# A change to a kernel

A Trainium2 kernel in Tile. Each change is traced through the code before it is run; then its result is given, and at the end why.

## The reference

~~~python
import jax, jax.numpy as jnp
from jax import lax
import numpy as np
D_MODEL = 1024
BATCH = 1
SEQ = 1024
DEPTH = 1
CTX_LEN = 256
GRID_W = 64
D_MIX = 1024
HEAD_DIM = 64
N_Q_HEADS = 8
N_KV_HEADS = 2
Q_PER_KV = N_Q_HEADS // N_KV_HEADS
D_ATTN = N_Q_HEADS * HEAD_DIM
D_KV = N_KV_HEADS * HEAD_DIM
N_GM_GROUPS = 8
GM_GROUP_DIM = 64
D_GM = N_GM_GROUPS * GM_GROUP_DIM
CHUNK = 128
Q_BLOCK = 128
D_IN = D_ATTN + 2 * D_KV + 2 * D_GM
ROPE_THETA = 10000.0
N_EXPERTS = 16
CAPACITY_FACTOR = 2
EXPERT_FF = 2048
EPS = 1e-6
kernel_name = "hybrid_gqa_gmlp_ecmoe_dit_layer"
def rmsnorm(x, g):
    xf = x.astype(jnp.float32)
    y = xf * lax.rsqrt(jnp.mean(xf * xf, axis=-1, keepdims=True) + EPS)
    return (y * g.astype(jnp.float32)).astype(x.dtype)
def adaln(cvec, w_mod, b_mod):
    m = jax.nn.silu(cvec) @ w_mod + b_mod
    return jnp.split(m, 6, axis=-1)
def axial_rope(row, col):
    n_freq = HEAD_DIM // 4
    inv = ROPE_THETA ** (-jnp.arange(n_freq, dtype=jnp.float32) / n_freq)
    ang = jnp.concatenate([row[:, None].astype(jnp.float32) * inv,
                           col[:, None].astype(jnp.float32) * inv], axis=-1)
    return jnp.cos(ang), jnp.sin(ang)
def apply_rope(x, cos, sin):
    shape = (cos.shape[0],) + (1,) * (x.ndim - 3) + (cos.shape[-1],)
    cos = cos.reshape(shape).astype(x.dtype)
    sin = sin.reshape(shape).astype(x.dtype)
    x1, x2 = jnp.split(x, 2, axis=-1)
    return jnp.concatenate([x1 * cos - x2 * sin, x1 * sin + x2 * cos], axis=-1)
def modulate(x, g, shift, scale):
    return rmsnorm(x, g) * (1 + scale) + shift
def split_in_proj(w_in):
    return jnp.split(w_in, [D_ATTN, D_ATTN + 2 * D_KV], axis=1)
def queries(h, w_q, q_gain):
    b, n = h.shape[:2]
    return rmsnorm((h @ w_q).reshape(b, n, N_KV_HEADS, Q_PER_KV, HEAD_DIM), q_gain)
def keys_values(h, w_kv, k_gain):
    b, n = h.shape[:2]
    k, v = jnp.split(h @ w_kv, 2, axis=-1)
    k = rmsnorm(k.reshape(b, n, N_KV_HEADS, HEAD_DIM), k_gain)
    return k, v.reshape(b, n, N_KV_HEADS, HEAD_DIM)
def gqa_attend(q, k, v):
    b, nq = q.shape[:2]
    scale = HEAD_DIM ** -0.5
    def block(qb):
        s = jnp.einsum('bqkgd,bskd->bkgqs', qb, k).astype(jnp.float32) * scale
        p = jax.nn.softmax(s, axis=-1).astype(v.dtype)
        return jnp.einsum('bkgqs,bskd->bqkgd', p, v)
    nb = nq // Q_BLOCK
    qb = jnp.moveaxis(q.reshape(b, nb, Q_BLOCK, N_KV_HEADS, Q_PER_KV, HEAD_DIM), 1, 0)
    o = lax.map(block, qb)
    return jnp.moveaxis(o, 0, 1).reshape(b, nq, D_ATTN)
def spatial_gating(h, w_gm, v_gain, w_s, b_s):
    b, n = h.shape[:2]
    u, vv = jnp.split(jax.nn.gelu(h @ w_gm, approximate=False), 2, axis=-1)
    vv = rmsnorm(vv, v_gain).reshape(b, n // CHUNK, CHUNK, N_GM_GROUPS, GM_GROUP_DIM)
    mixed = jnp.einsum('gij,bcjgd->bcigd', w_s, vv) + b_s.T[:, :, None]
    return u * mixed.reshape(b, n, D_GM)
def expert_choice_ffn(h, w_router, w1, w3, w2):
    n, d = h.shape[1], h.shape[2]
    cap = CAPACITY_FACTOR * n // N_EXPERTS
    aff = jax.nn.softmax((h @ w_router).astype(jnp.float32), axis=-1)
    gate, idx = lax.top_k(jnp.swapaxes(aff, 1, 2), cap)
    xe = jax.vmap(lambda hb, ib: hb[ib])(h, idx)
    hid = jax.nn.silu(jnp.einsum('becd,edf->becf', xe, w1)) * jnp.einsum('becd,edf->becf', xe, w3)
    ye = jnp.einsum('becf,efd->becd', hid, w2) * gate[..., None].astype(h.dtype)
    def scatter(yb, ib):
        return jnp.zeros((n, d), h.dtype).at[ib.reshape(-1)].add(yb.reshape(-1, d))
    return jax.vmap(scatter)(ye, idx)
def hybrid_layer(xl, xc, c, c_ctx, cos, sin, w_mod, b_mod, g_mix, g_ffn, w_in, q_gain, k_gain,
                 v_gain, w_s, b_s, w_out, w_router, w1, w3, w2, update_ctx):
    sh1, sc1, gt1, sh2, sc2, gt2 = [m[:, None, :] for m in adaln(c, w_mod, b_mod)]
    csh1, csc1, cgt1, csh2, csc2, cgt2 = adaln(c_ctx, w_mod, b_mod)
    w_q, w_kv, w_gm = split_in_proj(w_in)
    hl = modulate(xl, g_mix, sh1, sc1)
    hc = modulate(xc, g_mix, csh1, csc1)
    kc, vc = keys_values(hc, w_kv, k_gain)
    ql = apply_rope(queries(hl, w_q, q_gain), cos, sin)
    kl, vl = keys_values(hl, w_kv, k_gain)
    kl = apply_rope(kl, cos, sin)
    k_all = jnp.concatenate([kl, kc], axis=1)
    v_all = jnp.concatenate([vl, vc], axis=1)
    mix_l = jnp.concatenate([gqa_attend(ql, k_all, v_all),
                             spatial_gating(hl, w_gm, v_gain, w_s, b_s)], axis=-1)
    xl_new = xl + gt1 * (mix_l @ w_out)
    xl_new = xl_new + gt2 * expert_choice_ffn(modulate(xl_new, g_ffn, sh2, sc2), w_router, w1, w3, w2)
    if update_ctx:
        qc = queries(hc, w_q, q_gain)
        mix_c = jnp.concatenate([gqa_attend(qc, kc, vc),
                                 spatial_gating(hc, w_gm, v_gain, w_s, b_s)], axis=-1)
        xc = xc + cgt1 * (mix_c @ w_out)
        xc = xc + cgt2 * expert_choice_ffn(modulate(xc, g_ffn, csh2, csc2), w_router, w1, w3, w2)
    return xl_new, xc
def setup_inputs(seed: int = 0) -> dict:
    key = jax.random.key(seed)
    ks = jax.random.split(key, 21)
    f32 = jnp.float32
    L = DEPTH
    def nrm(k, shape, s):
        return jax.random.normal(k, shape, f32) * s
    return {
        "x": nrm(ks[0], (BATCH, SEQ, D_MODEL), 1.0),
        "c": nrm(ks[1], (BATCH, D_MODEL), 1.0),
        "ctx": nrm(ks[2], (BATCH, CTX_LEN, D_MODEL), 1.0),
        "c_ctx": nrm(ks[3], (D_MODEL,), 1.0),
        "w_mod": nrm(ks[4], (L, D_MODEL, 6 * D_MODEL), D_MODEL ** -0.5),
        "b_mod": nrm(ks[5], (L, 6 * D_MODEL), 0.02),
        "g_mix": 1.0 + nrm(ks[6], (L, D_MODEL), 0.02),
        "g_ffn": 1.0 + nrm(ks[7], (L, D_MODEL), 0.02),
        "w_in": nrm(ks[8], (L, D_MODEL, D_IN), D_MODEL ** -0.5),
        "q_gain": 1.0 + nrm(ks[9], (L, HEAD_DIM), 0.02),
        "k_gain": 1.0 + nrm(ks[10], (L, HEAD_DIM), 0.02),
        "v_gain": 1.0 + nrm(ks[11], (L, D_GM), 0.02),
        "w_s": nrm(ks[12], (L, N_GM_GROUPS, CHUNK, CHUNK), CHUNK ** -0.5),
        "b_s": 1.0 + nrm(ks[13], (L, N_GM_GROUPS, CHUNK), 0.02),
        "w_out": nrm(ks[14], (L, D_MIX, D_MODEL), D_MIX ** -0.5),
        "w_router": nrm(ks[15], (L, D_MODEL, N_EXPERTS), D_MODEL ** -0.5),
        "w1": nrm(ks[16], (L, N_EXPERTS, D_MODEL, EXPERT_FF), D_MODEL ** -0.5),
        "w3": nrm(ks[17], (L, N_EXPERTS, D_MODEL, EXPERT_FF), D_MODEL ** -0.5),
        "w2": nrm(ks[18], (L, N_EXPERTS, EXPERT_FF, D_MODEL), EXPERT_FF ** -0.5),
        "g_final": 1.0 + nrm(ks[19], (D_MODEL,), 0.02),
    }
def reference(x, c, ctx, c_ctx, w_mod, b_mod, g_mix, g_ffn, w_in, q_gain, k_gain, v_gain,
              w_s, b_s, w_out, w_router, w1, w3, w2, g_final):
    n_lat = x.shape[1]
    rows = n_lat // GRID_W
    row = jnp.repeat(jnp.arange(rows), GRID_W)
    col = jnp.tile(jnp.arange(GRID_W), rows)
    cos, sin = axial_rope(row, col)
    xl, xc = x, ctx
    for layer in range(DEPTH):
        xl, xc = hybrid_layer(xl, xc, c, c_ctx, cos, sin, w_mod[layer], b_mod[layer], g_mix[layer],
                              g_ffn[layer], w_in[layer], q_gain[layer], k_gain[layer], v_gain[layer],
                              w_s[layer], b_s[layer], w_out[layer], w_router[layer], w1[layer],
                              w3[layer], w2[layer], update_ctx=layer + 1 < DEPTH)
    return rmsnorm(xl, g_final)
_drawn_inputs = setup_inputs
def setup_inputs(seed=0):
    import zlib
    import numpy as np
    out = dict(_drawn_inputs(seed))
    spreads = {}
    factors = {'ctx': 4.481,
     'g_mix': 2.947,
     'g_ffn': 2.778,
     'q_gain': 8.0,
     'k_gain': 8.0,
     'v_gain': 4.111,
     'b_s': 3.405,
     'g_final': 2.832}
    for name, (base, spread) in spreads.items():
        noise = np.random.default_rng([zlib.crc32(name.encode()), seed]).standard_normal(out[name].shape)
        drawn = base * np.exp(spread * noise) if base else spread * noise
        out[name] = __import__('jax').numpy.asarray(drawn.astype(out[name].dtype))
    for name, factor in factors.items():
        out[name] = (out[name] * factor).astype(out[name].dtype)
    return out
~~~

## The kernel

This version passes the check below. Parts that the changes do not touch are left out, as marked.

~~~python
from contextlib import ExitStack
from itertools import chain, cycle
import concourse.bass as bass
import concourse.tile as tile
from concourse import mybir
from concourse._compat import with_exitstack
F32 = mybir.dt.float32
F32R = mybir.dt.float32r
BF = mybir.dt.bfloat16
I32 = mybir.dt.int32
AF = mybir.ActivationFunctionType
OP = mybir.AluOpType
AX = mybir.AxisListType
PSUM = bass.MemoryType.PSUM
P = 128
D = 1024
S = 1024
CTX = 256
NT = S // P
NC = CTX // P
NK = NT + NC
DJ = D // P
HD = 64
NQ = 8
NKV = 2
QPK = NQ // NKV
NE = 16
CAP = 128
FF = 2048
EPS = 1e-6
BIG = 4096.0
def rows(ap, r0, nr, c0, nc_):
    w = ap.shape[-1]
    return bass.AP(tensor=ap.tensor, offset=ap.offset + r0 * w + c0,
                   ap=[[w, P], [P * w, nr // P], [1, nc_]])
def bcast(ap, n):
    return bass.AP(tensor=ap.tensor, offset=ap.offset, ap=[[0, P], [1, n]])
@with_exitstack
def layer(ctx: ExitStack, tc: tile.TileContext, a, out, dbg=None):
    nc = tc.nc
    dbg = dbg or {}
    def pool(name, bufs=1, side=None, **kw):
        return tc.alloc_tile_pool(name=name, bufs=bufs, side=side, reuse_waits="tile", **kw)
# ... lines 44 to 48 left out
    def w_pair():
        return [[whl.tile([P, 2, 512], F32R, name=n) for n in ("whi", "wlo")] for _ in range(2)]
    def w_part(pair, jj):
        return [w[:, jj % 2, :] for w in pair[jj // 2]]
    ident = consts.tile([P, P], F32, name="ident")
    nc.gpsimd.memset(ident, 1.0)
    nc.gpsimd.affine_select(out=ident, in_=ident, compare_op=OP.is_equal, fill=0.0, base=0,
                            pattern=[[-1, P]], channel_multiplier=1)
    sel4 = consts.tile([4, 2], F32, name="sel4")
    nc.vector.tensor_add(sel4, ident[:4, 0:2], ident[:4, 2:4])
    mhalf = consts.tile([P, 20], F32, name="mhalf")
    nc.vector.memset(mhalf, -0.5)
    junk = consts.tile([P, 1], F32, name="junk")
    onec = consts.tile([P, 1], F32, name="onec")
    nc.vector.memset(onec, 1.0)
    def rsqrt_mean(dst, ss, n, w):
        nc.vector.tensor_scalar(dst, ss, 1.0 / n, EPS, op0=OP.mult, op1=OP.add)
        nc.gpsimd.tensor_tensor(dst, dst, mhalf[:, :w], op=OP.pow)
    NV = 32 + 48 + 8
    colv = consts.tile([P, NV], F32, name="colv")
    csil = consts.tile([P, DJ, 2], F32, name="csil")
    c4 = consts.tile([P, DJ, 4], F32R, name="c4")
    modc = consts.tile([P, 16, 2], F32, name="modc")
    modl = consts.tile([P, 32], F32, name="modl")
    B1, B2 = modc[:, 0:8, :], modl[:, 8:16]
    G1 = consts.tile([P, DJ, 2], F32, name="G1")
    G2 = consts.tile([P, DJ], F32, name="G2")
    wr = consts.tile([P, DJ, NE], F32, name="wr")
    brow = consts.tile([P, NE], F32, name="brow")
    affs = consts.tile([P, NT, NE], F32, name="affs")
    gate = consts.tile([P, NE], F32, name="gate")
    idx = consts.tile([P, NE], I32, name="idx")
    mixp = pool("mixp")
    HA = [mixp.tile([P, 2, DJ, P], F32R, name=f"H{i}") for i in range(2)]
    gms = pool("gms")
    def gm_tile(dt):
        return gms.tile([P, 4096], dt, name="gm")
    kvp = pool("kvp")
    K1 = kvp.tile([P, NKV, NK * P], F32R, name="K1")
    V = kvp.tile([P, NK * NKV, HD], F32, name="V")
    cosG, sinG = (kvp.tile([P, NT, 2, 32], F32, name=n) for n in ("cosG", "sinG"))
    QD = [kvp.tile([P, NQ, 2, HD], F32, name="qd")]
    pa = pool("pa", 1)
    HL = [kvp.tile([P, 4, DJ, P], F32R, name="HL0")]
    def h1_tiles(dt):
        return [kvp.tile([P, 4, DJ, P], dt, name=n) for n in ("HL1", "HH1")]
    def h_part(w, t):
        return (HA[t // 2][:, t % 2] if t < 4 else HH1[:, t - 4]) if w == 0 else HL[t // 4][:, t % 4]
    psA = pool("psA", 1, space=PSUM)
    xs = pool("xs", 1, side="right")
    mS = tc.manual_schedule()
    mS.__enter__()
    vecs = xs.tile([NV, P], F32, name="vecs")
# ... lines 102 to 104 left out
    pv = psA.tile([P, 512], F32, name="tp", bufs=3)
# ... lines 106 to 108 left out
    nc.vector.tensor_sub(c4[:, :, 2:4], csil, c4[:, :, 0:2].bitcast(F32))
    def split_to(hi, lo, src, eng=None):
        nc.scalar.copy(hi, src)
        (eng or nc.vector).tensor_tensor(lo, src, hi.bitcast(F32), op=OP.subtract)
    XS = {}
    gm4 = gm_tile(F32)
    def x_load(kt):
        XS[kt] = gm4[:, (kt - 4) * D:(kt - 3) * D] if 4 <= kt < 8 else xs.tile(
            [P, D], F32, name="x", bufs=4)
        nc.sync.dma_start(XS[kt], a["x"][kt * P:(kt + 1) * P, :] if kt < NT else
                          a["ctx"][(kt - NT) * P:(kt - NT + 1) * P, :])
    def x_prep(kt):
        x = XS[kt]
        jk = xs.tile([P, D], BF, name="jk")
        r = xs.tile([P, 1], F32, name="r", bufs=3)
        nc.scalar.activation(jk, x, AF.Square, accum_out=r)
        rsqrt_mean(r, r, D, 1)
        yield
        nc.vector.tensor_scalar(x, x, r, None, op0=OP.mult)
        yield
    def x_steps(kts):
        gs = [x_prep(kt) for kt in kts]
        next(gs[0])
        for g, g2 in zip(gs, gs[1:] + [iter(())]):
            next(g2, None)
            yield
            next(g)
            yield
    def modulate(g, n, j):
        i = 1 if g == 2 else 0
        pt = psA.tile([P, 512], F32, name="tp", bufs=3)[:, :n * P]
        for t in range(n):
            nc.tensor.transpose(pt[:, t * P:(t + 1) * P], XS[g * 4 + t][:, j * P:(j + 1) * P], ident)
        h = xs.tile([P, 512], F32, name="h", bufs=2)[:, :n * P]
        pv, hv = (w.rearrange("p (t c) -> p t c", t=n) for w in (pt, h))
        parts = [(slice(0, 2), HA[0]), (slice(2, 4), HA[1])] if g == 0 else [(slice(0, n), HH1 if g == 1 else HHC)]
        for t, hi in parts:
            nc.scalar.activation(hi[:, :, j, :], pv[:, t], AF.Identity, scale=G1[:, j, i:i + 1], bias=B1[:, j, i:i + 1])
        nc.vector.tensor_scalar(h, pt, G1[:, j, i:i + 1], B1[:, j, i:i + 1], op0=OP.mult, op1=OP.add)
        for t, hi in parts:
            nc.vector.tensor_sub(HL[g][:, t, j, :], hv[:, t], hi[:, :, j, :].bitcast(F32))
    def kv_group(g, side, steps):
        n = 2 if g == 2 else 4
        ps = [psA.tile([P, 512], F32, name="pj", bufs=4) for _ in range(n)]
        modulate(g, n, 0)
        modulate(g, n, 1)
        if g == 0:
            split_to(*wkv2, rkv[:, 2:4, :])
        for j in range(DJ):
            if j + 2 < DJ:
                modulate(g, n, j + 2)
            for t in range(n):
                hh = (HHC[:, t] if g == 2 else h_part(0, g * 4 + t))[:, j, :]
                hl = HL[g][:, t, j, :]
                nc.tensor.matmul(ps[t][:, :256], hh, wkv[j // 4][0][:, j % 4, :], start=(j == 0), stop=False)
                nc.tensor.matmul(ps[t][:, :256], hh, wkv[j // 4][1][:, j % 4, :], start=False, stop=False)
                nc.tensor.matmul(ps[t][:, :256], hl, wkv[j // 4][0][:, j % 4, :], start=False, stop=(j == DJ - 1))
            for _ in range(steps):
                next(side, None)
        for t in range(n):
            kt = g * 4 + t
            nc.scalar.copy(kraw[:, kt], ps[t][:, :128].rearrange("p (g d) -> p g d", g=NKV))
            nc.scalar.copy(V[:, kt * NKV:(kt + 1) * NKV], ps[t][:, 128:256].rearrange("p (g d) -> p g d", g=NKV))
    pm1 = psA.tile([P, 512], F32, name="pk", bufs=1)[:, :32].rearrange("p (b i) -> p b i", i=2)
    wraw = [rawp.tile([P, 4, 512], F32, name="raw") for _ in range(2)]
# ... lines 174 to 176 left out
    wraw += [rawp.tile([P, 4, 512], F32, name="raw") for _ in range(2)]
    CB = (2, 3, 0, 1)
    def mod_load(n):
        nc.sync.dma_start(wraw[n], rows(a["w_mod"], n % 2 * 512, 512, CB[n // 2] * 512, 512))
    def mod_rows(n):
        jh = n % 2
        if jh == 0:
            XS["pr"] = psA.tile([P, 512], F32, name="pj", bufs=4)
# ... lines 185 to 189 left out
        for jj in range(4):
# ... lines 191 to 194 left out
            nc.tensor.matmul(pr[:4, :], c4[:, j, :], wh, start=(j == 0), stop=False)
            nc.tensor.matmul(pr[:4, :], c4[:, j, :], wl, start=False, stop=(j == DJ - 1))
    def mod_columns(n, pr):
        mr = xs.tile([P, 512], F32, name="h", bufs=2)[:4]
        nc.vector.tensor_copy(mr, pr[:4, :])
        for b in range(4):
            nc.tensor.matmul(pm1[:, CB[n] * 4 + b, :], mr[:, b * P:(b + 1) * P], sel4, start=True, stop=True)
# ... lines 202 to 210 left out
    for n in range(8):
        mod_rows(n)
        if n == 2:
            pv = psA.tile([P, 512], F32, name="tp", bufs=3)
            nc.tensor.transpose(pv[:, :NV], vecs, ident[:NV, :NV])
            nc.vector.tensor_copy(colv, pv[:, :NV])
            gmixc, gffnc, bmodc, bsc = colv[:, 16:24], colv[:, 24:32], colv[:, 32:80], colv[:, 80:88]
        if n % 2 == 0 and n:
            mod_columns(n // 2 - 1, pr)
        pr = XS["pr"]
# ... lines 221 to 227 left out
    wkv = w_pair()
    xst = x_steps(range(4))
    next(xst)
    mod_columns(3, pr)
    for _ in range(2):
        next(xst)
    nc.vector.tensor_tensor(modc, pm1, bmodc[:, :16].unsqueeze(2).to_broadcast([P, 16, 2]), op=OP.add)
    nc.vector.scalar_tensor_tensor(G1, modc[:, 8:16, :], 1.0, gmixc.unsqueeze(2).to_broadcast([P, DJ, 2]),
                                   op0=OP.add, op1=OP.mult)
    for _ in xst:
# ... lines 238 to 240 left out
    wraw = [rawp.tile([P, 4, 512], F32, name="raw") for _ in range(2)]
# ... lines 242 to 244 left out
    def w_steps():
        for jh in range(2):
            for jj in range(4):
                split_to(*w_part(wb[jh], jj), wraw[jh][:, jj, :], nc.gpsimd)
                yield
    wkv2 = wkv[1]
    wkv = [[w.rearrange("p a b -> p (a b)").rearrange("p (j c) -> p j c", j=4) for w in h] for h in wkv]
    cosT, sinT = (pa.tile([P, NT, 32], F32, name=n) for n in ("cosT", "sinT"))
    qgb = pa.tile([P, 2, 32], F32, name="qgb")
    kgb = pa.tile([P, HD], F32, name="kgb")
    vgb = pa.tile([P, 512], F32, name="vgb")
    wsT = pa.tile([P, 8, P], F32, name="wsT")
    kraw = pa.tile([P, NK, NKV, HD], F32, name="kraw")
    for kt in (8, 9):
        x_load(kt)
    hl1, HH1 = h1_tiles(F32R)
    HL.append(hl1)
    kv_group(0, x_steps(range(4, 8)), 1)
    ws = chain(x_steps((8, 9)), w_steps())
    kv_group(1, ws, 1)
    gmc = gm_tile(F32R).rearrange("p (i t j c) -> p i t j c", i=2, t=2, j=DJ)
    HHC = gmc[:, 0]
    HL.append(gmc[:, 1])
    kv_group(2, ws, 1)
# ... lines 269 to 274 left out
    wsr = pq_.tile([P, 8, P], F32, name="kr")
    nc.sync.dma_start(wsr, a["w_s"].rearrange("g i j -> i g j"))
    NS = 3 * NT
    C0 = (768 + 512, 768, 0)
    plan = {}
    def at(s, k, f, *args):
        plan.setdefault((s, k), []).append((f, args))
    wst = [wb, [None, None], [None, None]]
    wrest = rawp.tile([P, 4, 512], F32, name="raw")
    def w_load(n, jh, jj):
        r0 = jh * 512 + jj * P
        nc.sync.dma_start(wrest[:, jj, :], a["w_in"][r0:r0 + P, C0[n]:C0[n] + 512])
    def w_split(n, jh, jj):
        if jj == 0:
            wst[n][jh] = w_pair()
        split_to(*w_part(wst[n][jh], jj), wrest[:, jj, :], nc.vector if jh and jj % 2 == 0 else nc.gpsimd)
    for n in (1, 2):
        s0 = (n - 1) * NT
# ... lines 293 to 297 left out
    wg = rawp.tile([P, 4, 512], F32, name="raw")
    gs = {}
    def g_load(n):
        if n < 64:
            cb, j = divmod(n, DJ)
            nc.sync.dma_start(wg[:, n % 4, :], a["w_mod"][j * P:(j + 1) * P, 2048 + cb * 512:2560 + cb * 512])
    def g_unit(n):
        cb, j = divmod(n, DJ)
        if n < 64:
            if j == 0:
                gs[cb] = pq_.tile([P, 512], F32, name="g", bufs=2)
# ... lines 309 to 313 left out
        if j == 2 and cb:
            gs["pm"] = psA.tile([P, 512], F32, name="pk", bufs=1)
            for b_ in range(4):
                nc.tensor.matmul(gs["pm"][:, b_:b_ + 1], gs[cb - 1][:, b_ * P:(b_ + 1) * P], onec, start=True, stop=True)
        if j == 4 and cb:
            c = (cb - 1) * 4
            nc.vector.tensor_tensor(modl[:, c:c + 4], gs["pm"][:, :4], bmodc[:, 16 + c:20 + c], op=OP.add)
# ... lines 321 to 331 left out
    def k_norm(step):
        kv = kraw.rearrange("p t g d -> p (t g) d")
        if step == 0:
            ks["big"] = pq_.tile([P, NK, NKV, HD], F32, name="big")
            ks["ss"] = pq_.tile([P, NK * NKV], F32, name="kss")
# ... lines 337 to 345 left out
        if step == 4:
            ks["kr"] = pq_.tile([P, NT, NKV * 2, 32], F32, name="kr")
# ... lines 348 to 360 left out
    def k_pair(t2, step):
        if step == 0:
            kd = ks["kd"] = pq_.tile([P, 2, NKV, 2, HD], F32, name="vp")
# ... lines 364 to 367 left out
        if step == 1:
            pk = psA.tile([P, 512], F32, name="tp", bufs=3)
# ... lines 370 to 384 left out
    def ws_transposed():
        for h in range(2):
            pw = psA.tile([P, 512], F32, name="tp", bufs=3)
            for g in range(4):
                nc.tensor.transpose(pw[:, g * P:(g + 1) * P], wsr[:, h * 4 + g, :], ident)
            nc.scalar.copy(wsT[:, h * 4:h * 4 + 4, :], pw.rearrange("p (g i) -> p g i", g=4))
# ... lines 391 to 393 left out
    def v_norm(t):
        vg = vst[t] = pq_.tile([P, 512], F32, name="vv", bufs=2)
        nc.scalar.activation(vg, ps[t], AF.Gelu)
        sq = pq_.tile([P, 512], BF, name="jk")
        r = vst["r", t] = pq_.tile([P, 1], F32, name="r", bufs=2)
        nc.scalar.activation(sq, vg, AF.Square, accum_out=r)
        rsqrt_mean(r, r, 512, 1)
    def v_gain(t):
        if t % 2 == 0:
            vst["vp"] = pq_.tile([P, 8, 2, 64], F32, name="vp")
        nc.vector.scalar_tensor_tensor(vst["vp"][:, :, t % 2, :], vst[t].rearrange("p (g d) -> p g d", g=8),
                                       vst["r", t], vgb.rearrange("p (g d) -> p g d", g=8), op0=OP.mult, op1=OP.mult)
    def v_mix(t, hf):
        pm = vst["pm", hf] = psA.tile([P, 512], F32, name="tp", bufs=3).rearrange("p (g s d) -> p g s d", g=4, s=2)
        for gg in range(4):
            nc.tensor.matmul(pm[:, gg], wsT[:, hf * 4 + gg, :], vst["vp"][:, hf * 4 + gg], start=True, stop=True)
    def v_bias(t, hf):
        for s_ in range(2):
            nc.vector.tensor_tensor(
                gmall[t + s_].rearrange("p (g d) -> p g d", g=8)[:, hf * 4:hf * 4 + 4, :], vst["pm", hf][:, :, s_, :],
                bsc[:, hf * 4:hf * 4 + 4].unsqueeze(2).to_broadcast([P, 4, 64]), op=OP.add)
    for t in range(NT):
        at(t + 1, 0, v_norm, t)
        at(t + 1, 4, v_gain, t)
        if t % 2:
            for hf in range(2):
                at(t + 2, hf, v_mix, t - 1, hf)
                at(t + 2, 2 + hf, v_bias, t - 1, hf)
    gmt = gm_tile(F32)
    gmall = [gmt[:, t * 512:(t + 1) * 512] for t in range(NT)]
    def u_gate(s):
        u = pq_.tile([P, 512], F32, name="vv", bufs=2)
        nc.scalar.activation(u, ps[s], AF.Gelu)
        nc.gpsimd.tensor_tensor(gmall[s - NT], gmall[s - NT], u, op=OP.mult)
    for s in range(NT, 2 * NT):
        at(s + 1, 4 if s == NT else 0, u_gate, s)
    qall = []
    def q_tables():
        g = qgb[:, None].to_broadcast([P, NT, 2, 32])
        nc.gpsimd.tensor_tensor(cosG, cosT.unsqueeze(2).to_broadcast([P, NT, 2, 32]), g, op=OP.mult)
        nc.gpsimd.tensor_tensor(sinG, sinT.unsqueeze(2).to_broadcast([P, NT, 2, 32]), g, op=OP.mult)
    at(14, 7, q_tables)
    qst = {}
    def q_norm(t):
        if t == 0:
            qst["tmp"] = pq_.tile([P, NK, NKV, HD], F32, name="big").rearrange("p t g d -> p (t g d)")
        sq = qst["tmp"][:, :512]
        nc.scalar.activation(sq, ps[2 * NT + t], AF.Square)
        ss = qst["ss", t] = kvp.tile([P, NQ], F32, name="ss", bufs=2)
        nc.vector.tensor_reduce(out=ss, in_=sq.rearrange("p (h d) -> p h d", h=NQ), axis=AX.X, op=OP.add)
        rsqrt_mean(ss, ss, HD, NQ)
    def q_gain(t):
        if t < NT - 1:
            qn = pq_.tile([P, NQ, HD], F32, name="vv", bufs=2)
        else:
            qn = pb_.tile([P, 512], F32, name="pf", bufs=4).rearrange("p (h d) -> p h d", h=NQ)
# ... lines 450 to 458 left out
    def q_rotate(t):
        qn = qst[t]
        xv = qn.rearrange("p h (s i) -> p h s i", s=2)
        if t % 4 == 0:
            w = mixp.tile([P, 2048], F32, name=f"H{t // 4}")
            qall.extend(w[:, i * 512:(i + 1) * 512] for i in range(4))
        dv = qall[t].rearrange("p (h s i) -> p h s i", h=NQ, s=2)
        ts = qst["tmp"][:, 512:1024] if t < NT - 1 else pb_.tile([P, 512], F32, name="pf", bufs=4)
# ... lines 467 to 479 left out
    def small_loads():
        nc.sync.dma_start(qgb.rearrange("p s i -> p (s i)"), bcast(a["q_gain"], HD))
        nc.sync.dma_start(wr, a["w_router"].rearrange("(j p) e -> p j e", p=P))
    at(10, 0, small_loads)
    hflat = [w.rearrange("p t j c -> p (t j c)") for w in (HL[0], HL[1], HH1)]
    K2 = hflat[0][:, :2560].rearrange("p (g k) -> p g k", g=NKV)
    QAB = [[hflat[0][:, 2560:3072], hflat[0][:, 3072:3584]], [hflat[0][:, 3584:], hflat[1][:, 3584:]]]
    VH, VL = (hflat[i][:, :(1 + 2 * NK * NKV) * HD] for i in (1, 2))
    def k_second(g):
        nc.scalar.copy(K2[:HD, g], K1[:HD, g])
    def k_ones():
        nc.gpsimd.memset(K2[HD:].bitcast(F32), 1.0 / HD)
    def exp_table():
        nc.scalar.activation(junk, onec, AF.Exp)
    def v_ones():
        for w, val in ((VH, 1.0), (VL, 0.0)):
            w = w.rearrange("p (b d) -> p b d", d=HD)
            nc.gpsimd.memset(w[:, ::2, :].bitcast(F32), val)
    def v_split():
        hi, lo = (w.rearrange("p (b d) -> p b d", d=HD)[:, 1::2, :] for w in (VH, VL))
        split_to(hi, lo, V)
    at(17, 1, exp_table)
    at(20, 1, k_ones)
# ... lines 503 to 506 left out
    HORD = (0, 2, 1, 3)
    U = {}
    def head(u, psum, tags):
        ptile = lambda k: psum.tile([P, 512], F32, name=tags[k][0], bufs=tags[k][1])
# ... lines 511 to 521 left out
        QA, QB = QAB[0][u % 2], QAB[1][u % 2]
# ... lines 523 to 525 left out
        mx = kvp.tile([P, QPK, 3], F32, name="mx", bufs=2)
# ... lines 527 to 543 left out
        m4 = kvp.tile([P, QPK], F32, name="m4", bufs=2)
# ... lines 545 to 553 left out
    def head0(n):
        for _ in range(n):
            next(h0, None)
# ... lines 557 to 559 left out
    for s in range(NS):
        n, t = divmod(s, NT)
        p = ps[s] = psA.tile([P, 512], F32, name="pj", bufs=4)
        hh, hl = h_part(0, t), h_part(1, t)
        for j in range(DJ):
            hi, lo = w_part(wst[n][j // 4], j % 4)
            nc.tensor.matmul(p, hh[:, j, :], hi, start=(j == 0), stop=False)
            nc.tensor.matmul(p, hh[:, j, :], lo, start=False, stop=False)
            nc.tensor.matmul(p, hl[:, j, :], hi, start=False, stop=(j == DJ - 1))
            for f, args in plan.pop((s, j), ()):
                f(*args)
# ... lines 571 to 573 left out
    for _ in h0:
# ... lines 575 to 581 left out
    def dump(name, tl):
        if name in dbg:
            nc.gpsimd.dma_start(dbg[name], tl)
    psB = pool("psB", 1, space=PSUM)
    gt1b = pb_.tile([P, D], F32, name="gt1b")
    def gate_row(psum, dst, c0, hf):
        pb = psum.tile([P, 512], F32, name="tp", bufs=2)
        for jj in range(4):
            j = c0 + hf * 4 + jj
            nc.tensor.transpose(pb[:, jj * P:(jj + 1) * P], modl[:, j:j + 1].to_broadcast([P, P]), ident)
        nc.scalar.copy(dst[:, hf * 512:(hf + 1) * 512], pb)
    def gates():
        nc.vector.scalar_tensor_tensor(G2, modl[:, 16:24], 1.0, gffnc, op0=OP.add, op1=OP.mult)
        pr = psB.tile([P, 512], F32, name="tp", bufs=2)
        for j in range(DJ):
            nc.tensor.matmul(pr[:, :NE], B2[:, j:j + 1].to_broadcast([P, P]), wr[:, j, :], start=(j == 0),
                             stop=(j == DJ - 1))
        nc.vector.tensor_copy(brow, pr[:, :NE])
        nc.vector.tensor_tensor(wr, wr, G2.unsqueeze(2).to_broadcast([P, DJ, NE]), op=OP.mult)
        yield
        for hf in range(2):
            gate_row(psB, gt1b, 0, hf)
            yield
    def scores(u, kt):
        QA, QB = U[u]
        g = u % NKV
        pst = psB.tile([P, 512], F32, name="st", bufs=2)
        nc.tensor.matmul(pst, K1[:, g, kt * P:(kt + 1) * P], QA, start=True, stop=False)
        nc.tensor.matmul(pst, K2[:, g, kt * P:(kt + 1) * P], QB, start=False, stop=True)
        pf = pb_.tile([P, 512], F32, name="pf", bufs=4)
        nc.scalar.activation(pf, pst, AF.Exp, scale=HD ** -0.5)
        ph = pb_.tile([P, 512], F32R, name="ph", bufs=LAG + 1)
        if kt in PH_ACT or (u == 0 and kt == 0):
            nc.scalar.copy(ph, pf)
        else:
            nc.vector.tensor_copy(ph, pf)
        pl = pb_.tile([P, 512], F32R, name="pl", bufs=LAG + 1)
        (nc.vector if kt in PL_DVE else nc.gpsimd).tensor_tensor(pl, pf, ph.bitcast(F32), op=OP.subtract)
        return ph, pl
    def values(u, k, ph, pl):
        t, g = divmod(u, NKV)
        if k == 0:
            U["po", u] = psB.tile([P, 512], F32, name="po", bufs=2)
        po = U["po", u]
        b = (k * NKV + g) * 2 * HD
        for o, blk in enumerate((slice(b + HD, b + 3 * HD), slice(b, b + 2 * HD))):
            sl = slice(o * 256, (o + 1) * 256)
            for n, (st, mv) in enumerate(((VH, ph), (VL, ph), (VH, pl))):
                nc.tensor.matmul(po[:, sl], st[:, blk], mv[:, sl], start=(k == 0 and o == 0 and n == 0),
                                 stop=(k == NK - 1 and n == 2), skip_group_check=True)
        if k == NK - 1:
            del U["po", u], U[u]
            rec = pb_.tile([P, 256], F32, name="rec", bufs=1)
# ... lines 635 to 641 left out
    def w_out(cb, jh, later=None):
        raw = rawp.tile([P, 4, 512], F32, name="raw")
# ... lines 644 to 653 left out
        else:
            later.append(raw)
    wlast = []
    NU = NT * NKV
    LAG = 5
    PL_DVE, PH_ACT = (), (0, 2, 4, 5, 6, 8)
    parts = {}
    nxt = iter(())
    side = chain(gates(), w_out(0, 0), w_out(0, 1), w_out(1, 0), w_out(1, 1, wlast))
    CT, CP = {}, {"ps": psB}
    def c_load(t, step):
        if step == 0:
            CT["x", t] = CP["p"].tile([P, D], F32, name="xr", bufs=3)
            nc.sync.dma_start(CT["x", t], a["x"][t * P:(t + 1) * P, :])
        if step == 1:
            if t:
                mh, ml = (CP["p"].tile([P, DJ, P], F32R, name=n, bufs=2) for n in ("mh", "ml"))
            else:
                m0 = rawp.tile([P, 2, DJ, P], F32R, name="raw")
                mh, ml = m0[:, 0], m0[:, 1]
            CT["m", t] = mh, ml
            split_to(mh[:, :4, :], ml[:, :4, :], qall[t].rearrange("p (j t) -> p j t", j=4), nc.gpsimd)
        if step == 2:
            CT["g"] = CP["ps"].tile([P, 512], F32, name="tp", bufs=2)
# ... lines 678 to 684 left out
    C_AT = 12
    for i in range(NU * NK + LAG):
        u, kt = divmod(i, NK)
        if i < NU * NK:
            if kt == 0:
                nxt = head(u + 1, psB, (("tp", 2), ("ap", 2))) if u + 1 < NU else iter(())
            parts[i] = scores(u, kt)
            for _ in range(3 if kt < NK - 1 else 99):
                if next(nxt, 0) == 0:
                    break
        if u >= 3 and i % 6 == 0:
            next(side, None)
        if i == LAG + NK:
            with tc.issue_after(U["rec"].ins):
                q_rotate(NT - 1)
        if i >= LAG:
            values(*divmod(i - LAG, NK), *parts.pop(i - LAG))
        if i >= NU * NK - C_AT and (i - NU * NK + C_AT) % 2 == 0 and i < NU * NK - C_AT + 8:
            c_load(0, 1 + (i - NU * NK + C_AT) // 2)
    for _ in side:
# ... lines 705 to 717 left out
    w4 = [raw4.tile([P, 4, 512], F32R, name="raw") for _ in range(2)]
    wob[1][1] = [[w[:, h * 2:h * 2 + 2, :] for w in w4] for h in range(2)]
    upper = pc_.tile([P, P], BF, name="upper")
    nc.gpsimd.memset(upper, 1.0)
    nc.gpsimd.affine_select(out=upper, in_=upper, compare_op=OP.is_gt, fill=0.0, base=0,
                            pattern=[[1, P]], channel_multiplier=-1)
    ones_bf = pc_.tile([P, P], BF, name="ones_bf")
    nc.vector.memset(ones_bf, 1.0)
    slots = rt.tile([P, CAP], F32, name="slots")
    nc.gpsimd.iota(slots, pattern=[[1, CAP]], base=-int(BIG), channel_multiplier=0,
                   allow_small_or_imprecise_dtypes=True)
    info = rt.tile([P, NT, NE, 5], BF, name="info")
    pos = rt.tile([P, NT, NE], F32, name="pos")
    for t in range(NT):
        nc.vector.memset(info[:, t, :, 0:1], float(t))
    pio = pc_.tile([P, 1], F32, name="pio")
    nc.gpsimd.iota(pio, pattern=[[0, 1]], base=0, channel_multiplier=1, allow_small_or_imprecise_dtypes=True)
    nc.vector.tensor_copy(info[:, :, :, 1], pio[:, :, None].to_broadcast([P, NT, NE]))
    def cleaners(x, n):
        d = n // 2
        while d:
            y = pc_.tile([NE, CAP], F32, name="bit", bufs=4)
            xv, yv = (v.rearrange("e (b s d) -> e b s d", s=2, d=d) for v in (x, y))
            nc.vector.tensor_tensor(yv[:, :, 0, :], xv[:, :, 0, :], xv[:, :, 1, :], op=OP.max)
            nc.vector.tensor_tensor(yv[:, :, 1, :], xv[:, :, 0, :], xv[:, :, 1, :], op=OP.min)
            x = y
            d //= 2
            yield
        return x
    TOP = {}
    def sort_chunk(t, src):
        h = CAP // 2
        l = pc_.tile([NE, CAP], F32, name="l", bufs=2)
# ... lines 751 to 759 left out
        x = pc_.tile([NE, CAP], F32, name="bit", bufs=4)
# ... lines 761 to 764 left out
        if 0 < t < NT - 1:
            y = pc_.tile([NE, CAP], F32, name="bit", bufs=4)
# ... lines 767 to 769 left out
        if t < NT - 1:
            y = pc_.tile([NE, CAP], F32, name="top", bufs=2)
# ... lines 772 to 775 left out
    def c_proj(t, cb, j):
        if j == 0:
            CT["ps", cb] = psC.tile([P, 512], F32, name="pj", bufs=3)
        ps, (mh, ml) = CT["ps", cb], CT["m", t]
        hi, lo = w_part(wob[cb][j // 4], j % 4)
        nc.tensor.matmul(ps, mh[:, j, :], hi, start=(j == 0), stop=False)
        nc.tensor.matmul(ps, mh[:, j, :], lo, start=False, stop=False)
        nc.tensor.matmul(ps, ml[:, j, :], hi, start=False, stop=(j == DJ - 1))
    def c_half(t, cb):
        if cb == 0:
            CT["sq", t] = pc_.tile([P, 4], F32, name="sq", bufs=3)
        xh_ = CT["x", t][:, cb * 512:(cb + 1) * 512]
        nc.vector.tensor_add(xh_, CT["ps", cb], xh_)
        jk = pc_.tile([P, 512], BF, name="jk", bufs=1)
        nc.scalar.activation(jk, xh_, AF.Square, accum_out=CT["sq", t][:, cb:cb + 1])
    def c_mean(t, cb):
        sq = CT["sq", t]
        if cb == 0:
            nc.vector.tensor_scalar(sq[:, 0:1], sq[:, 0:1], 1.0, D * EPS, op0=OP.mult, op1=OP.add)
        else:
            nc.vector.tensor_scalar(sq[:, 1:2], sq[:, 1:2], sq[:, 0:1], 1.0 / D, op0=OP.add, op1=OP.mult)
            nc.gpsimd.tensor_tensor(sq[:, 2:3], sq[:, 1:2], mhalf[:, :1], op=OP.pow)
    def c_norm(t):
        xr = CT["x", t]
        nc.sync.dma_start(acc[t * P:(t + 1) * P, :], xr)
        xn = pc_.tile([P, D], F32, name="xn", bufs=2)
        if t == NT - 1:
            nc.scalar.mul(xn, xr, CT["sq", t][:, 2:3])
        else:
            nc.gpsimd.tensor_scalar(xn, xr, CT["sq", t][:, 2:3], None, op0=OP.mult)
        nc.sync.dma_start(xn2d[t * P:(t + 1) * P, :], xn)
    def c_turn(t, hf):
        CT["t"] = psC.tile([P, 512], F32, name="tp", bufs=2)
        for jj in range(4):
            nc.tensor.transpose(CT["t"][:, jj * P:(jj + 1) * P],
                                CT["x", t][:, (hf * 4 + jj) * P:(hf * 4 + jj + 1) * P], ident)
    def c_copy(t):
        CT["xT"] = pc_.tile([P, 4, P], F32, name="xT", bufs=2)
        nc.scalar.copy(CT["xT"], CT["t"].rearrange("p (j t) -> p j t", j=4))
    def c_logits(t, hf):
        if hf == 0:
            CT["pl", t] = psC.tile([P, 512], F32, name="pr", bufs=3)
        for jj in range(4):
            j = hf * 4 + jj
            nc.tensor.matmul(CT["pl", t][:, :NE], CT["xT"][:, jj, :], wr[:, j, :], start=(j == 0), stop=(j == DJ - 1))
    def c_soft(t, step):
        if step == 0:
            CT["lg"] = lg = pc_.tile([P, NE], F32, name="lg", bufs=2)
            CT["st"] = st = pc_.tile([P, 4], F32, name="stt", bufs=2)
# ... lines 825 to 831 left out
        if step == 2:
            CT["pT"] = psC.tile([P, 512], F32, name="pr", bufs=3)
            nc.tensor.transpose(CT["pT"][:NE, :P], affs[:, t, :], ident)
        if step == 3:
            dst = pc_.tile([NE, CAP], F32, name="adst", bufs=2)
            nc.vector.tensor_copy(dst, CT["pT"][:NE, :P])
            CT["run"] = chain(CT["run"], sort_chunk(t, dst))
    def c_sort(n):
        for _ in range(n):
            next(CT["run"], None)
    pools = {"raw1": rawp, "raw2": raw2, "raw4": raw4, "pe": pe_, "gt": gtp}
    r1, r2, r3, r4, r5 = (((f"raw{k}", "raw"),) for k in range(1, 6))
    ONCE = {3: (("pe", "thl"), ("pe", "ye")), 12: (("gt", "gt2b"), ("pe", "xc")), 16: (("pd", "xa"),)}
    FIRST = (r1, r1, r2, r2, r2, r3, r3, r3, r3, r4, r4)
    TURN = (r1, r1, r2, r5, r5, r5, r2, r2, r3, r3, r3, r3, r4, r4)
    SIZE = {r1: 2, r2: 3, r3: 4, r4: 2, r5: 3}
    NQT = NE * 4
    BLK, HALF = [], []
# ... lines 850 to 861 left out
    NB = len(BLK)
    BLK += [rows(acc, k * 256, 256, 0, D) for k in range(NT // 2)]
    raws, after = {}, {}
    PLACE = [ONCE.get(n) for n in range(len(BLK))]
# ... lines 866 to 873 left out
    after = {k: [n for p, n in after if p == k] for k, _ in after}
    early, mid, late, behind = ([n for n in after[None] if any(p in ps for p, _ in PLACE[n])] for ps in (
        ("raw1", "raw2", "pe"), ("raw3",), ("raw4", "pd"), ("raw5",)))
    def load(n, gate=None):
        if n >= len(BLK):
            return
        ts = [pools[p].tile([P, 4 // len(PLACE[n]), 512], F32, name=nm) for p, nm in PLACE[n]]
        if gate is not None:
            gate(ts[0][:, 0, 0:1], 0.0)
        flat = lambda t: t.rearrange("p a b -> p (a b)")
        tls = ts if n != NB - 1 else [ts[0][:, hf * 2:hf * 2 + 2, :] for hf in range(2)]
        m = BLK[n].shape[1] // len(tls)
        for k, tl in enumerate(tls):
            nc.sync.dma_start(flat(tl).rearrange("p (j c) -> p j c", j=m), BLK[n][:, k * m:(k + 1) * m, :])
        raws[n] = ts if len(ts) == 2 else [ts[0][:, hf * 2:hf * 2 + 2, :] for hf in range(2)]
# ... lines 889 to 892 left out
    SORTS = (2, 2, 2, 2, 2, 1, 1, 1, 1, 2, 2, 2, 2, 1, 2, 1)
    TAIL = (2, 3, 3, 1, 3, 2, 1, 99)
# ... lines 895 to 913 left out
    def free_mix():
        gms.release()
        mixp.release()
        pools["raw3"] = pool("raw3", 4)
# ... lines 918 to 931 left out
    for _ in CT["run"]:
        pass
    S3, F = TOP["x"], TOP["f"]
    def parts(dst3, src):
        t1 = pc_.tile([P, NT, NE], F32, name="pos2")
        nc.vector.tensor_copy(dst3[:, :, :, 2], src)
        nc.vector.tensor_sub(t1, src, dst3[:, :, :, 2])
        nc.vector.tensor_copy(dst3[:, :, :, 3], t1)
        nc.vector.tensor_sub(t1, t1, dst3[:, :, :, 3])
        nc.vector.tensor_copy(dst3[:, :, :, 4], t1)
    parts(info, affs)
    mm = pc_.tile([NE, CAP + 1], F32, name="mm")
# ... lines 944 to 946 left out
    vstar = pc_.tile([NE, 1], F32, name="vstar")
    nc.vector.tensor_reduce(out=vstar, in_=mm, axis=AX.X, op=OP.max)
    pth = psC.tile([P, 512], F32, name="pr", bufs=3)
    nc.tensor.transpose(pth[:, 0:NE], vstar.to_broadcast([NE, P]), ident[:NE, :NE])
    ge = pc_.tile([P, NT, 2, NE], BF, name="ge")
# ... lines 952 to 954 left out
    pp_ = psC.tile([P, 512], F32, name="pr", bufs=3)
    pn = psC.tile([P, 512], F32, name="pr", bufs=3)
# ... lines 957 to 964 left out
    above = pc_.tile([P, 1, NE], F32, name="above")
    nc.vector.tensor_copy(above[:, 0, :], pn[:, :NE])
    pos2 = pc_.tile([P, NT, NE], F32, name="pos2")
# ... lines 968 to 977 left out
    sel = rt.tile([P, NE, 5], F32, name="sel")
    pools.update(raw5=raw5, pd=pd)
    for nm, n in (("xa", 2 * D), ("xb", 2 * D), ("xe", D), ("s", 512), ("row", 2 + NT)):
        pd.tile([P, n], F32, name=nm)
    pairs = {}
    LP = 1
    def split(m, eng=None):
        if m < len(HALF):
            n, hf = HALF[m][:2]
            pairs[m] = [whl.tile([P, 2, 512], F32R, name=nm) for nm in ("whi", "wlo")]
# ... lines 988 to 1006 left out
    CH = {}
    def choose(e, step):
        if step == 0:
            CH["oh"] = rt.tile([P, NT, CAP], BF, name="oh", bufs=1)
            nc.vector.tensor_tensor(CH["oh"], slots[:, None, :].to_broadcast([P, NT, CAP]),
                                    pos[:, :, e:e + 1].to_broadcast([P, NT, CAP]), op=OP.is_equal)
        if step == 1:
            px = CH["px"] = psD.tile([P, 512], F32, name="tp", bufs=2)
# ... lines 1015 to 1022 left out
    XE, G = {}, {}
    def gather(e):
        G["xe"] = pd.tile([P, D], F32, name="xe", bufs=1)
        nc.gpsimd.indirect_dma_start(out=G["xe"], out_offset=None, in_=xn2d,
                                     in_offset=bass.IndirectOffsetOnAxis(ap=idx[:, e:e + 1], axis=0))
    def x_turn(e, hf):
        if hf == 0:
            t = pd.tile([P, 2, DJ, P], F32R, name="xa" if e % 2 else "xb")
            XE[e] = t[:, 0], t[:, 1]
        G["pt", hf] = psD.tile([P, 512], F32, name="tp", bufs=2)
        for jj in range(4):
            nc.tensor.transpose(G["pt", hf][:, jj * P:(jj + 1) * P],
                                G["xe"][:, (hf * 4 + jj) * P:(hf * 4 + jj + 1) * P], ident)
    def x_scale(hf):
        G["xf", hf] = (rt.tile([P, 512], F32, name="oh") if hf else G["xe"][:, :512]).rearrange("p (j t) -> p j t", j=4)
        for jj in range(4):
            j, p = hf * 4 + jj, G["pt", hf][:, jj * P:(jj + 1) * P]
            if hf:
                nc.vector.tensor_scalar(G["xf", hf][:, jj, :], p, G2[:, j:j + 1], B2[:, j:j + 1], op0=OP.mult, op1=OP.add)
            else:
                nc.scalar.activation(G["xf", hf][:, jj, :], p, AF.Identity, scale=G2[:, j:j + 1], bias=B2[:, j:j + 1])
    def x_split(e, hf):
        hs = slice(hf * 4, hf * 4 + 4)
        split_to(XE[e][0][:, hs, :], XE[e][1][:, hs, :], G["xf", hf])
    def silu(i):
        s = G["s"] = pd.tile([P, 512], F32, name="s", bufs=1)
        nc.scalar.activation(s, PS[i][0], AF.Silu)
    def hidden(i):
        nc.vector.tensor_mul(G["s"], G["s"], PS[i][1])
    def h_turn(i):
        G["ph"] = psD.tile([P, 512], F32, name="tp", bufs=2)
        for k in range(4):
            nc.tensor.transpose(G["ph"][:, k * P:(k + 1) * P], G["s"][:, k * P:(k + 1) * P], ident)
    def h_high(i):
        t = pe_.tile([P, 2, 4, P], F32R, name="thl" if i < NQT - 1 else "ye")
        G["th", i], G["tl", i] = t[:, 0], t[:, 1]
        nc.scalar.copy(G["th", i], G["ph"].rearrange("p (j t) -> p j t", j=4))
    def h_low(i):
        nc.vector.tensor_sub(G["tl", i], G["ph"].rearrange("p (j t) -> p j t", j=4), G["th", i].bitcast(F32))
    def y_scale(e, cb):
        if cb == 0:
            G["ye"] = pe_.tile([P, D], F32, name="ye")
        sl = slice(cb * 512, (cb + 1) * 512)
        nc.vector.scalar_tensor_tensor(G["ye"][:, sl], PY[e][cb], gate[:, e:e + 1], G["gt2b"][:, sl], op0=OP.mult, op1=OP.mult)
    def y_add(e):
        nc.gpsimd.indirect_dma_start(out=acc, out_offset=bass.IndirectOffsetOnAxis(ap=idx[:, e:e + 1], axis=0),
                                     in_=G["ye"], in_offset=None, compute_op=OP.add)
    def last_rows():
        G["gf"] = pd.tile([P, D], F32, name="xe", bufs=1)
        nc.gpsimd.dma_start(G["gf"], bcast(a["g_final"], D))
        io = rt.tile([P, 512], F32, name="oh", bufs=1)
        nc.gpsimd.iota(io, pattern=[[1, 512]], base=0, channel_multiplier=0, allow_small_or_imprecise_dtypes=True)
        row = G["row"] = pd.tile([P, 2 + NT], F32, name="row")
# ... lines 1076 to 1078 left out
        G["oh"] = pd.tile([P, 2, NT, P], F32R, name="xb")[:, 0]
# ... lines 1080 to 1082 left out
    def g_row(hf):
        if hf == 0:
            G["gt2b"] = gtp.tile([P, D], F32, name="gt2b")
        gate_row(psD, G["gt2b"], 24, hf)
    plan = {}
    PS, PY = {}, {}
# ... lines 1089 to 1093 left out
        steps = ((i, 9), (i, 11), (i + 1, 0), (i + 1, 2)) if i < NQT - 1 else ((i, 7), (i, 8), (i, 9), (i, 9))
# ... lines 1095 to 1114 left out
    WA, WB, WC = 10, 3, 8
    def warm(n):
        pw = psD.tile([P, 512], F32, name="tp", bufs=2)
        for _ in range(n):
            nc.tensor.matmul(pw, XE["w"][:, 0, :P], XE["w"][:, 0, :], start=True, stop=True)
# ... lines 1120 to 1126 left out
    LA = 4
    k, now, ahead = 0, 0, 6
    for h, (n, hf, i, w, part) in enumerate(HALF):
# ... lines 1130 to 1139 left out
        if w == "w2":
            e, q = divmod(i - 1, 4)
            if q == 0 and part == 0:
                PY[e] = [psD.tile([P, 512], F32, name=f"py{c}", bufs=1) for c in range(2)]
# ... lines 1144 to 1151 left out
        else:
            if w == "w1" and part == 0:
                PS[i] = [psD.tile([P, 512], F32, name=f"p{c}", bufs=2) for c in (1, 3)]
# ... lines 1155 to 1165 left out
    yp = [whl.tile([P, 2, 512], F32R, name=nm) for nm in ("whi", "wlo")]
# ... lines 1167 to 1172 left out
    AHEAD = (3, 4, 5, 6, 7)
    def z_add(t, cb, eng):
        z = zs[t] = raws[NB + t // 2][t % 2].rearrange("p a b -> p (a b)")
        pz = psD.tile([P, 512], F32, name="tp" if eng is nc.gpsimd else ("p1", "p3")[cb], bufs=2)
        for w in range(2):
            nc.tensor.matmul(pz, G["oh"][:, t, :], yp[w][:, cb, :], start=(w == 0), stop=(w == 1))
        zc = z[:, cb * 512:(cb + 1) * 512]
        if eng is nc.gpsimd:
            pool_, nm = ((rt, "oh"), (pe_, "thl"), (pe_, "xc"))[t % 3]
            pc = pool_.tile([P, 512], F32, name=nm)
            nc.scalar.copy(pc, pz)
            pz = pc
        eng.tensor_tensor(zc, pz, zc, op=OP.add)
    def z_square(t):
        jk = pd.tile([P, D], BF, name="s", bufs=1)
        rs[t] = G["row"][:, 2 + t:3 + t]
        nc.scalar.activation(jk, zs[t], AF.Square, accum_out=rs[t])
    def z_norm(t):
        z, r = zs[t], rs[t]
        nc.vector.scalar_tensor_tensor(z, z, r, G["gf"], op0=OP.mult, op1=OP.mult)
        nc.sync.dma_start(out[t * P:(t + 1) * P, :], z)
# ... lines 1194 to 1209 left out
_INS = {"x": (S, D), "c": (D,), "ctx": (CTX, D), "c_ctx": (D,), "w_mod": (D, 6 * D), "b_mod": (6 * D,),
# ... lines 1211 to 1213 left out
def _tables(np):
    inv = np.float32(10000.0) ** (-np.arange(16, dtype=np.float32) / np.float32(16))
    n = np.arange(S)
    ang = np.concatenate([(n // 64).astype(np.float32)[:, None] * inv,
                          (n % 64).astype(np.float32)[:, None] * inv], axis=1).astype(np.float32)
    lay = lambda t: np.ascontiguousarray(t.astype(np.float32).reshape(NT, P, 32).transpose(1, 0, 2))
    return {"cos_t": lay(np.cos(ang)), "sin_t": lay(np.sin(ang))}
def kernel(**inputs):
# ... lines 1222 to 1228 left out
    for name, v in host.items():
        arrays[f"in_{name}_dram"] = v
        aps[name] = nc.dram_tensor(f"in_{name}_dram", v.shape, mybir.dt.from_np(v.dtype), kind="ExternalInput").ap()
    out = nc.dram_tensor("out_0_dram", (S, D), F32, kind="ExternalOutput").ap()
# ... lines 1233 to 1237 left out
~~~

## The check

Each version is built for the chip and then run in the instruction-level simulator with its race detector on. The run must end, and the outputs must be finite and agree with the reference within bounds. A version can fail by a data race, a semaphore race, a deadlock, NaN or inf, wrong values, a read of memory that it has not written, or a refusal by the build. The simulator fills memory that was never written with NaN and refuses most reads of bytes that still belong to an earlier tile. Tile gives a tile its slot at its first write; tiles of one tag take their slots in the order in which the code first writes them, while other ready work may be reordered; a deadlock over slots is found when the kernel is built.

## Change 1, to the kernel above

~~~diff
--- before.py
+++ after.py
@@ -134,6 +134,7 @@
             yield
             next(g)
             yield
+    LOW_P = ((), (), ())
     def modulate(g, n, j):
         i = 1 if g == 2 else 0
         pt = psA.tile([P, 512], F32, name="tp", bufs=3)[:, :n * P]
@@ -141,29 +142,36 @@
             nc.tensor.transpose(pt[:, t * P:(t + 1) * P], XS[g * 4 + t][:, j * P:(j + 1) * P], ident)
         h = xs.tile([P, 512], F32, name="h", bufs=2)[:, :n * P]
         pv, hv = (w.rearrange("p (t c) -> p t c", t=n) for w in (pt, h))
-        parts = [(slice(0, 2), HA[0]), (slice(2, 4), HA[1])] if g == 0 else [(slice(0, n), HH1 if g == 1 else HHC)]
+        parts = [(slice(0, 2), HA[0]), (slice(2, 4), HA[1])] if g == 0 else [(slice(0, n), HH1 if g == 1 else HHC[0])]
         for t, hi in parts:
             nc.scalar.activation(hi[:, :, j, :], pv[:, t], AF.Identity, scale=G1[:, j, i:i + 1], bias=B1[:, j, i:i + 1])
         nc.vector.tensor_scalar(h, pt, G1[:, j, i:i + 1], B1[:, j, i:i + 1], op0=OP.mult, op1=OP.add)
         for t, hi in parts:
-            nc.vector.tensor_sub(HL[g][:, t, j, :], hv[:, t], hi[:, :, j, :].bitcast(F32))
+            (nc.gpsimd if j in LOW_P[g] else nc.vector).tensor_tensor(HL[g][:, t, j, :], hv[:, t], hi[:, :, j, :].bitcast(F32),
+                                                                      op=OP.subtract)
     def kv_group(g, side, steps):
         n = 2 if g == 2 else 4
         ps = [psA.tile([P, 512], F32, name="pj", bufs=4) for _ in range(n)]
-        modulate(g, n, 0)
-        modulate(g, n, 1)
         if g == 0:
+            modulate(g, n, 0)
+            modulate(g, n, 1)
             split_to(*wkv2, rkv[:, 2:4, :])
         for j in range(DJ):
             if j + 2 < DJ:
                 modulate(g, n, j + 2)
+            elif g < 2:
+                if g == 1 and j + 2 == DJ:
+                    gmc = gm_tile(F32R).rearrange("p (i t j c) -> p i t j c", i=2, t=2, j=DJ)
+                    HHC.append(gmc[:, 0])
+                    HL.append(gmc[:, 1])
+                modulate(g + 1, 4 if g == 0 else 2, j + 2 - DJ)
             for t in range(n):
-                hh = (HHC[:, t] if g == 2 else h_part(0, g * 4 + t))[:, j, :]
+                hh = (HHC[0][:, t] if g == 2 else h_part(0, g * 4 + t))[:, j, :]
                 hl = HL[g][:, t, j, :]
                 nc.tensor.matmul(ps[t][:, :256], hh, wkv[j // 4][0][:, j % 4, :], start=(j == 0), stop=False)
                 nc.tensor.matmul(ps[t][:, :256], hh, wkv[j // 4][1][:, j % 4, :], start=False, stop=False)
                 nc.tensor.matmul(ps[t][:, :256], hl, wkv[j // 4][0][:, j % 4, :], start=False, stop=(j == DJ - 1))
-            for _ in range(steps):
+            for _ in range(steps[j]):
                 next(side, None)
         for t in range(n):
             kt = g * 4 + t
@@ -259,13 +267,11 @@
         x_load(kt)
     hl1, HH1 = h1_tiles(F32R)
     HL.append(hl1)
-    kv_group(0, x_steps(range(4, 8)), 1)
+    HHC = []
+    kv_group(0, x_steps(range(4, 8)), (0, 1, 2, 2, 2, 2, 1, 1))
     ws = chain(x_steps((8, 9)), w_steps())
-    kv_group(1, ws, 1)
-    gmc = gm_tile(F32R).rearrange("p (i t j c) -> p i t j c", i=2, t=2, j=DJ)
-    HHC = gmc[:, 0]
-    HL.append(gmc[:, 1])
-    kv_group(2, ws, 1)
+    kv_group(1, ws, (1,) * 8)
+    kv_group(2, ws, (1,) * 8)
     xs.release()
     pq_ = pool("pq", 1, side="right")
     nc.sync.dma_start(cosT, a["cos_t"])
~~~

### Trace

**Step 1. The hunks.**
- Hunk 1: adds `LOW_P = ((), (), ())`.
- Hunk 2, `modulate`: `HHC` becomes `HHC[0]`. The subtraction into `HL[g]` becomes `tensor_tensor` with `OP.subtract`, and `LOW_P[g]` picks the engine.
- Hunk 2, `kv_group`: the leading `modulate(g, n, 0/1)` calls stay for g=0 only. At j=6,7 of groups 0 and 1, `modulate(g+1, …, 0/1)` is traced early. The `gmc` tile (pool `gms`, tag "gm") is created at g=1, j=6. `steps` becomes a per-j tuple. Touched: PSUM tags "tp" (bufs 3) and "pj" (bufs 4), tag "h", `XS[4..9]`, `HH1`, `HL[1]`, `HL[2]`.
- Hunk 3: `HHC = []`, steps (0,1,2,2,2,2,1,1) for group 0 and ones for groups 1 and 2. The old `gmc` lines go.

**Step 2. Engine choice.** Every `LOW_P[g]` is empty, so the subtraction always runs on VectorE. Its inputs `hv` and `hi.bitcast(F32)` are SBUF tiles starting at partition 0, so they share a quadrant. The arithmetic is unchanged.

**Step 3. Are `XS[4..7]` normalised before the early transposes in group 0?** `x_prep` has two stages. A is Square plus `rsqrt_mean`; B is `tensor_scalar(x, x, r, …)` in place. Running `x_steps(range(4, 8))` by hand:
- next 1: A4, A5. next 2: B4.
- next 3: A6. next 4: B5.
- next 5: A7. next 6: B6.
- next 7: nothing. next 8: B7.

The side steps come at the end of each j. The cumulative count is j0: 0, j1: 1, j2: 3, j3: 5, j4: 7, j5: 9. B7 is therefore traced in j=5. `modulate(1, 4, 0)` is traced at the top of j=6 and reads `XS[4..7][:, 0:128]`, all four already scaled. Calls past the end return the default `None`. Tag "r" has bufs 3, and at most two are live at once (r4 and r5, then r5 and r6).

**Step 4. Are `XS[8]` and `XS[9]` normalised before the early transposes in group 1?** `ws = chain(x_steps((8, 9)), w_steps())` advances once per j: j0 A8 and A9, j1 B8, j2 nothing, j3 B9. j4 to j7 run four `w_steps`. `modulate(2, 2, 0)` comes at j=6, three trips after B9. It reads `XS[2*4+t]`, which is `XS[8]` and `XS[9]`, from the tag "x", with `i = 1` selecting the context scale and bias.

Group 2 then runs the remaining four `w_steps` at j0 to j3. Twelve steps in all are consumed as before.

**Step 5. Coverage of columns.** Group 1 gets j=0,1 from group 0's trips 6 and 7 (`j + 2 - DJ` = 0, 1), and j=2..7 from its own trips 0..5. Group 2 gets the same split from group 1. At g=2, j=6,7, `elif g < 2` is false and nothing extra is traced. Each `hh` and `hl` column is written two trips before its matmul.

**Step 6. Names at first use.** `HH1` and `HL[1]` are bound by `h1_tiles` and `HL.append(hl1)` before `kv_group(0, …)`. At g=1, j=6, `HHC.append` and `HL.append` precede `modulate(2, …)`, so `HHC[0]` and `HL[2]` exist. The shape is [P, 2, 8, 128], and `slice(0, 2)` matches.

**Step 7. The "gm" slot: can the earlier first write deadlock?** `gms = pool("gms")` has bufs 1. `gm4` holds `XS[4..7]`, and `gmc` takes the same slot at its first write. That write is the ScalarE activation `hi[:, :, j, :]` in `modulate(2, 2, 0)` at g=1, j=6.

`gm4`'s last access is the four transposes in `modulate(1, 4, 7)`, traced at g=1, j=5. That is earlier in program order. These transposes need:
- a "tp" slot, freed by the activation and `tensor_scalar` of a modulate three back;
- nothing from `gmc`.

The waiting activation therefore depends only on earlier work, and no cycle forms. No access to `gm4` is traced after `gmc` is first written. Had `gmc` been written ahead of `modulate(1, 4, 7)` at j=5, the slot would have been contested; `j + 2 == DJ` places it one trip after.

`gmt`, the next "gm" tile, follows group 2's last matmul as before.

**Step 8. Slots of `HL1`, `HH1` and "x".** `HL1` and `HH1` are now first written at g=0, j=6 instead of after group 0. In the printed lines these are the first tiles of their tags in `kvp`, since `h1_tiles` is called once there. In those lines no earlier holder shows.

`x_load(8)` and `x_load(9)` need "x" slots (bufs 4) held by `XS[0]` and `XS[1]`. Their last reads are in `modulate(0, 4, 7)` at g=0, j=5. The loads wait on SP. The early modulates at g=0, j=6,7 read `gm4`, not these tiles. The loads of tiles 0 to 7 are in lines left out.

**Step 9. PSUM slots and banks.** The pool holds "tp" 3 + "pj" 4 + "pk" 1 = 8 banks, the same as before. Group 0's four `ps` tiles hold all "pj" slots through j=7, while the early modulates use only "tp". Group 1's `ps` tiles get slots at their first matmul, after the `kraw` and `V` copies of group 0 release them. Those copies depend on group 0's matmuls alone.

On ScalarE the early activations now stand ahead of those copies. They wait on PE transposes that precede the j=6 and j=7 matmuls and need no "pj" slot.

The Trainium skill, "PSUM — Partial Sum Buffer", warns that a first matmul clears the written-bits of its whole bank. The transposes land in "tp" banks, distinct from the open "pj" groups, so the accumulations keep their bits. The same page warns that two engines reading one bank collide. ScalarE and VectorE both read `pt`, and Tile serialises same-bank pairs of two engines within a tensor.

**Step 10. Tag "h" and moved neighbours.** With bufs 2, each `h` is written and read inside one `modulate` on VectorE, so the rotation holds with the interleaved groups. `split_to(*wkv2, rkv[:, 2:4, :])` stays at g=0, ahead of j=4, where `wkv[1]` is first read. No explicit semaphores are added or removed, SBUF use does not grow, and `xs` is still released after group 2.

**Step 11. Weighing.** No fault was found. The riskiest new access is the first write of `gmc` into the single "gm" slot during group 1. It is closed by `if g == 1 and j + 2 == DJ`, which follows `gm4`'s last read at j=5. The second risk is the early read of `XS[7]`, closed by the step tuple reaching next 8 in j=5. The version is expected to pass, with values unchanged.

Verdict before the run: it passes the check (chance of passing: 90 in 100).

### Result

The version passed the check.

## Why change 1 passed

A near version gave wrong values:

~~~text
output 0 (1, 1024, 1024): relative error 2.693e-02 (under 2e-2 is asked for); farthest at (0, 384, 455): -0.11884597688913345 for -7.740915298461914
~~~

From that version to this one:

~~~diff
--- before.py
+++ after.py
@@ -135,4 +135,5 @@
             next(g)
             yield
+    LOW_P = ((), (), ())
     def modulate(g, n, j):
         i = 1 if g == 2 else 0
@@ -147,5 +148,6 @@
         nc.vector.tensor_scalar(h, pt, G1[:, j, i:i + 1], B1[:, j, i:i + 1], op0=OP.mult, op1=OP.add)
         for t, hi in parts:
-            nc.vector.tensor_sub(HL[g][:, t, j, :], hv[:, t], hi[:, :, j, :].bitcast(F32))
+            (nc.gpsimd if j in LOW_P[g] else nc.vector).tensor_tensor(HL[g][:, t, j, :], hv[:, t], hi[:, :, j, :].bitcast(F32),
+                                                                      op=OP.subtract)
     def kv_group(g, side, steps):
         n = 2 if g == 2 else 4
@@ -170,5 +172,5 @@
                 nc.tensor.matmul(ps[t][:, :256], hh, wkv[j // 4][1][:, j % 4, :], start=False, stop=False)
                 nc.tensor.matmul(ps[t][:, :256], hl, wkv[j // 4][0][:, j % 4, :], start=False, stop=(j == DJ - 1))
-            for _ in range(steps):
+            for _ in range(steps[j]):
                 next(side, None)
         for t in range(n):
@@ -267,8 +269,8 @@
     HL.append(hl1)
     HHC = []
-    kv_group(0, x_steps(range(4, 8)), 1)
+    kv_group(0, x_steps(range(4, 8)), (0, 1, 2, 2, 2, 2, 1, 1))
     ws = chain(x_steps((8, 9)), w_steps())
-    kv_group(1, ws, 1)
-    kv_group(2, ws, 1)
+    kv_group(1, ws, (1,) * 8)
+    kv_group(2, ws, (1,) * 8)
     xs.release()
     pq_ = pool("pq", 1, side="right")
~~~

The weak place is the early `modulate(g + 1, 4 if g == 0 else 2, j + 2 - DJ)`. At j=6 and j=7 of group 0 it transposes `XS[4..7]`, which `nc.vector.tensor_scalar(x, x, r, None, op0=OP.mult)` scales in place. The rule comes from the code: the scaling must be traced before the read. `x_steps(range(4, 8))` scales tile 7 at its eighth step.

The tuple `(0, 1, 2, 2, 2, 2, 1, 1)` sums to 0, 1, 3, 5, 7, 9, so the eighth step falls in j=5, before the first early read.

The near version took one step per trip: six before the read at j=6, seven before j=7. Columns 0 to 255 of tile 7 (rows 896 to 1023) were transposed unscaled. Tile orders such a read before the later write, so the values are finite and nothing races. The starting kernel was safe with one step per trip, because group 1 modulated after all eight.

`x` has unit variance, so `r` is near 1, which fits 2.693e-02 against 2e-2. Row 384 lies in tile 3; the error likely reached it through tile 7's keys and values or a changed expert choice. The message names neither. The same order would give wrong values on a chip (not run).

The trace in hindsight. Step 3 decided it; its counts (0, 1, 3, 5, 7, 9; B7 at the eighth step) recount correctly. Step 5's "Each `hh` and `hl` column is written two trips before its matmul" is false for group 0, whose columns 0 and 1 are written just ahead of the loop. Step 11 ranked the "gm" slot above `XS[7]`; the near version had the same `gmc` placement, ran to the end, and failed on values. That settles the slot doubt of step 7, whose remark on j=5 was not run. Step 8 (earlier holders of tags, loads of tiles 0 to 7) and step 10 (`rkv`) rested on left-out lines.

To carry over. When a read is pulled into an earlier loop trip and its tile is scaled in place by a generator that the loop steps, count the generator steps traced before the new read, for the last tile above all. Tile keeps the traced order of a read and a write of the same bytes, so a late scaling shows as wrong values, not as a race.
